# A change to a kernel

A Trainium2 kernel in raw Bass. Each change is traced through the code before it is run; then its result is given, and at the end why.

## The inputs

From the reference program:

~~~python
D_MODEL = 1024
BATCH = 1
SEQ = 256
DEPTH = 2
DEC_BATCH = 8
DEC_SEQ = 8
PAST_LEN = 2048
PAGE_SIZE = 128
N_A_LAYERS = DEPTH // 2
N_B_LAYERS = DEPTH - N_A_LAYERS
D_FF = 2816
CONV_W = 31
N_HEADS = 16
HEAD_DIM = D_MODEL // N_HEADS
N_KV = 4
GROUP = N_HEADS // N_KV
CMP_STRIDE = 16
L_CMP = 2 * CMP_STRIDE
CMP_HID = 128
SEL_BLK = 64
N_SELECT = 16
WINDOW = 512
W_BLK = 128
N_BAND = WINDOW // W_BLK + 1
SEL_QBLK = 16
N_KV_ROWS = 6
N_PAGED = 4
EPS = 1e-6
NEG = -1e30
FORCE = 1e9
F32 = jnp.float32
kernel_name = 'yoco_conformer_conv_nsa_step'
_drawn_inputs = setup_inputs
def setup_inputs(seed: int = 0) -> dict:
    key = jax.random.key(seed)
    ks = jax.random.split(key, 32)
    n_pages = PAST_LEN // PAGE_SIZE
    n_pool = (5 * DEC_BATCH * n_pages) // 4
    wbuf = min(WINDOW, PAST_LEN)
    def nrm(i, shape, scale=1.0):
        return jax.random.normal(ks[i], shape, F32) * scale
    page_table = jax.random.permutation(ks[3], n_pool)[:DEC_BATCH * n_pages]
    page_table = page_table.reshape(DEC_BATCH, n_pages).astype(jnp.int32)
    return {
        'x_prompt': nrm(0, (BATCH, SEQ, D_MODEL)),
        'x_sample': nrm(1, (DEC_BATCH, DEC_SEQ, D_MODEL)),
        'cache_kv': nrm(2, (n_pool, PAGE_SIZE, N_PAGED, N_KV, HEAD_DIM)),
        'page_table': page_table,
        'state_kv_win': nrm(4, (DEC_BATCH, wbuf, N_KV_ROWS - N_PAGED, N_KV, HEAD_DIM)),
        'state_conv': nrm(5, (N_A_LAYERS, DEC_BATCH, CONV_W - 1, D_MODEL), 0.5),
        'norm_g': 1.0 + nrm(6, (DEPTH, 3, D_MODEL), 0.02),
        'w_ff_in': nrm(7, (DEPTH, 2, D_MODEL, 2 * D_FF), D_MODEL ** -0.5),
        'w_ff_out': nrm(8, (DEPTH, 2, D_FF, D_MODEL), D_FF ** -0.5),
        'w_pw1': nrm(9, (N_A_LAYERS, D_MODEL, 2 * D_MODEL), D_MODEL ** -0.5),
        'w_dw': nrm(10, (N_A_LAYERS, CONV_W, D_MODEL), CONV_W ** -0.5),
        'b_dw': nrm(11, (N_A_LAYERS, D_MODEL), 0.01),
        'ln_g': 1.0 + nrm(12, (N_A_LAYERS, D_MODEL), 0.02),
        'ln_b': nrm(13, (N_A_LAYERS, D_MODEL), 0.01),
        'w_pw2': nrm(14, (N_A_LAYERS, D_MODEL, D_MODEL), D_MODEL ** -0.5),
        'g_kv': 1.0 + nrm(15, (D_MODEL,), 0.02),
        'w_kv': nrm(16, (D_MODEL, N_KV_ROWS * N_KV * HEAD_DIM), D_MODEL ** -0.5),
        'w_cmp1': nrm(17, (2, L_CMP, HEAD_DIM, CMP_HID), (L_CMP * HEAD_DIM) ** -0.5),
        'b_cmp1': nrm(18, (2, CMP_HID), 0.01),
        'w_cmp2': nrm(19, (2, CMP_HID, HEAD_DIM), CMP_HID ** -0.5),
        'b_cmp2': nrm(20, (2, HEAD_DIM), 0.01),
        'pe_cmp': nrm(21, (2, L_CMP, HEAD_DIM), 0.1),
        'w_qg': nrm(22, (N_B_LAYERS, D_MODEL, N_HEADS * HEAD_DIM + 3 * N_HEADS), D_MODEL ** -0.5),
        'w_o': nrm(23, (N_B_LAYERS, N_HEADS * HEAD_DIM, D_MODEL), (N_HEADS * HEAD_DIM) ** -0.5),
        'g_final': 1.0 + nrm(24, (D_MODEL,), 0.02),
    }
def setup_inputs(seed=0):
    import zlib
    import numpy as np
    out = dict(_drawn_inputs(seed))
    spreads = {}
    factors = {'b_dw': 4.247,
     'ln_g': 4.234,
     'ln_b': 8.0,
     'g_kv': 8.276,
     'b_cmp1': 59.328,
     'b_cmp2': 35.039,
     'g_final': 8.031,
     'pe_cmp': 6.192}
    for name, (base, spread) in spreads.items():
        noise = np.random.default_rng([zlib.crc32(name.encode()), seed]).standard_normal(out[name].shape)
        drawn = base * np.exp(spread * noise) if base else spread * noise
        out[name] = __import__('jax').numpy.asarray(drawn.astype(out[name].dtype))
    for name, factor in factors.items():
        out[name] = (out[name] * factor).astype(out[name].dtype)
    return out
~~~

## The kernel

This version passes the check below. Parts that the changes do not touch are left out, as marked.

~~~python
from contextlib import ExitStack
import numpy as np
import concourse.bass as bass
from concourse import mybir
from concourse.alu_op_type import AluOpType as ALU
ACT = mybir.ActivationFunctionType
F32 = mybir.dt.float32
F32R = mybir.dt.float32r
I32 = mybir.dt.int32
AX_X = mybir.AxisListType.X
P = 128
D = 1024
KT = D // P
SEQ = 256
NB = 8
NQ = 8
TS = NB * NQ
T = SEQ + TS
# ... lines 19 to 22 left out
NKV = 4
# ... lines 24 to 27 left out
NPAGE = 16
PAST = NPAGE * PAGE
NPOOL = 160
CS = 16
NCH = PAST // CS
NCP = SEQ // CS
# ... lines 34 to 47 left out
V_NORM, V_KV, V_FINAL, V_BDW, V_LNG, V_LNB = 0, 48, 56, 64, 72, 80
V_B1, V_B2, V_PE, V_ROWS = 88, 90, 91, 123
S_SEL, S_NEW, S_WIN, S_WNEW, S_CMP = 0, PAST, PAST + TS, PAST + TS + WIN, PAST + 2 * TS + WIN
S_COLS = S_CMP + P
CREDIT = 2
# ... lines 53 to 96 left out
class Phase:
# ... lines 98 to 101 left out
        self.end = self.base + n
    def upto(self, i, u, ahead=0):
        return i * 2 + (self.base + 2 * ahead + u + 1)
    def loaded(self, i, ahead=0):
# ... lines 106 to 116 left out
class Seen:
# ... lines 118 to 124 left out
    def wait(self, eng, sem, k=1):
        eng.wait_ge(sem, self.add(sem, k))
def program(nc, ins, outs, where):
    with ExitStack() as ctx:
        def sb(name, *shape, dt=F32):
            return ctx.enter_context(nc.sbuf_tensor(name, list(shape), dt))
        def both(name, n):
            with nc.sbuf_tensor(name + "_f32", [P, n], F32) as f:
                pass
            return f, sb(name + "_f32r", P, n, dt=F32R)
        def sem(name):
            return ctx.enter_context(nc.semaphore(name))
        const = sb("const", P, where["sel_bias"][0])
        xT = sb("xT", P, KT, T)
# ... lines 139 to 145 stand in the diff
        vcp = sb("vcp", NCP, 256)
        rows = sb("rows", P, 2, 6, 256)
        rowsS = sb("rowsS", TS, 6, 256)
        kT = sb("kT", P, 2, 2, T)
        w2 = sb("w2", P, 2, HD)
# ... lines 151 to 160 stand in the diff
        tmp = sb("tmp", P, 4, T)
        ptab = sb("ptab", P, NB, dt=I32)
        ptabf = sb("ptabf", P, NB)
        ptrow = sb("ptrow", 1, P, dt=I32)
        cidx = sb("cidx", P, NB * CS, dt=I32)
        cslot = sb("cslot", P, CS, dt=I32)
        gateP = sb("gateP", P, 2, 48)
# ... lines 168 to 173 left out
        PS = [PSA[:, i, :] for i in range(8)]
# ... lines 175 to 177 left out
        ident, meanm = cn("ident"), cn("mean")
# ... lines 179 to 181 left out
        def area(a, at, *shape):
            n = int(np.prod(shape))
            names = "abcd"[:len(shape)]
            return a[:, at:at + n].rearrange(f"p ({' '.join(names)}) -> p {' '.join(names)}",
                                             **dict(zip(names, shape))) if len(shape) > 1 else a[:, at:at + n]
# ... lines 187 to 204 left out
        xin = area(GF, 0, 3, D)
        full = area(GF, 0, KT, FULL_W)
        fullS = full[:, :, PROMPT_W:].rearrange("p k (b r) -> p k b r", b=NB)
        rowsf = rows[:, :, :, :].rearrange("p t c d -> p (t c d)")
        convS = rowsf[0:TS, 0:D]
        convP = rowsf[0:HIST, D:2 * D]
        hist = rowsf[0:120, 0:2 * D].rearrange("p (h d) -> p h d", h=2)
# ... lines 212 to 220 stand in the diff
        STGp = [area(GF, u * 4096, 8, 512) for u in range(2)]
        qT = area(GF, 8192, KT, T)
        w1p = area(GF, 8192 + KT * T, 2, 16, P)
        PT = area(GF, 8192 + KT * T, 23 * P)
        qbd = area(GF, 8192 + KT * T + 23 * P, 2, P)
        selb = area(HF, 0, PAST)
        KTb = area(SF, 0, 2, PAST)
        S = area(SF, 4096, S_COLS)
        KTw = area(SF, 4096 + S_COLS, 2, WIN)
        osb = tmp[:, 0, 0:256]
        ips = tmp[:, 1, 0:P]
        wst = [W[:, u, :].rearrange("p (r c) -> p r c", r=WR) for u in range(2)]
        oP = area(SF, 0, 2, 1024)
        SP_ = area(SF, 4104, 4, 528)
        PTp = area(SF, 4104 + 4 * 528, 2, 5, P)
# ... lines 236 to 242 stand in the diff
            gate_logits gate_sig gate_spread gate_out gate_mul dve_step
            qsl_ready p_scores p_biased p_max p_exp p_scaled p_turned p_PT p_out o_evac oP_turned oP_out
            win_stored attn_in
            kt_turned kt_out0 kt_out1 s_scores s_biased c_max c_exp c_scaled imp_sum imp_sumout imp_ready
            s_max s_exp s_scaled pt_turned pt_out o_ready o_copied o_turned o_out qbd_ready
            selb_loaded ptrow_loaded y_turned y_out pool_step""".split()
        m = {n: sem(n) for n in names}
        slab_loaded = [sem("slab_loaded0"), sem("slab_loaded1")]
        gathered = [sem("gathered0"), sem("gathered1")]
        half_used = [sem("half_used0"), sem("half_used1")]
        K_loaded, V_loaded, K_used, V_used = map(sem, ("K_loaded", "V_loaded", "K_used", "V_used"))
        win_loaded = [sem("win_loaded0"), sem("win_loaded1")]
        win_used = [sem("win_used0"), sem("win_used1")]
        SQ = 2 * KT
        OUTS_DOWN00 = FT + KT
# ... lines 258 to 263 stand in the diff
                with sp.Fori(0, ph.n // 2) as i:
                    for u in range(2):
                        sp.wait_ge(m["lo_ready"], ph.upto(i, u))
# ... lines 267 to 284 left out
            sp.dma_start(const[:, first], ins["const"][:, first]).then_inc(m["consts_loaded"], 16)
            sp.dma_start(xin[:, 0:2, :], ins["x_prompt"][0].rearrange("(t p) d -> p t d", p=P)) \
              .then_inc(m["x_loaded"], 16)
            sp.dma_start(xin[0:TS, 2, :], ins["x_sample"].rearrange("b t d -> (b t) d")).then_inc(m["x_loaded"], 16)
            def vload(row, n, src):
                sp.dma_start(vr[row:row + n, 0:P], src).then_inc(m["vecs_loaded"], 16)
# ... lines 291 to 296 left out
            for h in range(2):
                sp.dma_start(vr[V_B2:V_B2 + 1, h * HD:h * HD + HD], ins["b_cmp2"][0:1, :]).then_inc(m["vecs_loaded"], 16)
            vload(V_PE, 32, ins["pe_cmp"].rearrange("c (j s) d -> (c j) (s d)", s=2))
            wd = ins["w_dw"][0].rearrange("w (k p) -> (w k) p", p=P)
            for h in range(2):
                sp.dma_start(vr[0:124, P * (h + 1):P * (h + 2)], wd[124 * h:124 * h + 124]) \
                  .then_inc(m["vecs_loaded"], 16)
            ffn_up(0, 0)
            sp.dma_start(const[:, rest], ins["const"][:, rest]).then_inc(m["consts_loaded"], 16)
            pt = ins["page_table"]
            with nc.allow_non_contiguous_dma(reason="a table of 128 numbers"):
                for r in range(PAGE // CS):
                    sp.dma_start(ptab[r:P:PAGE // CS, :], pt.rearrange("b k -> k b")).then_inc(m["ptrow_loaded"], 16)
            sp.dma_start(ptrow[:, :], pt.rearrange("(a b) k -> a (b k)", a=1)).then_inc(m["ptrow_loaded"], 16)
            for h in range(2):
                sp.dma_start(hist[:, h, :], ins["state_conv"][0].rearrange("(h b) r d -> h (b r) d", h=2)[h]) \
                  .then_inc(m["hist_loaded"], 16)
            for c in range(2):
                sp.dma_start(w2[:, c, :], ins["w_cmp2"][c]).then_inc(m["misc_loaded"], 16)
            for g in range(NKV):
                sp.dma_start(b2v[0:1, g * HD:g * HD + HD], ins["b_cmp2"][1:2, :]).then_inc(m["misc_loaded"], 16)
            sp.dma_start(wg[:, :, :], ins["w_qg"][0][:, D:].rearrange("(k p) n -> p k n", p=P)) \
              .then_inc(m["misc_loaded"], 16)
# ... lines 320 to 326 left out
            sp.wait_ge(m["lo_ready"], PH["pw1"].end + CREDIT)
            for c in range(2):
                sp.dma_start(w1[:, c, :, :], ins["w_cmp1"][c].rearrange("(j s) d h -> (s d) j h", s=2)) \
                  .then_inc(m["w1_loaded"], 16)
            sp.wait_ge(m["kv_out"], 2 * NB)
            def wide(src):
                def load(i, u):
                    sp.dma_start(W256[u][RAW], src[:, :, bass.ds(i * 512 + u * 256, 256)]).then_inc(slab_loaded[u], 16)
# ... lines 335 to 340 left out
            def queries(i, u):
                for h in range(2):
                    for g in range(2):
                        sp.dma_start(W256[u][RAW][:, :, h * P + g * HD:h * P + g * HD + HD],
                                     wq[:, :, bass.ds(i * 512 + (g * 256 + (2 * u + h) * HD), HD)]) \
                          .then_inc(slab_loaded[u], 16)
            slabs("q", queries)
            sp.wait_ge(m["kv_stored"], 16)
            sp.wait_ge(m["evac_done"], OUTS_DOWN10 + CREDIT)
            for u in range(2):
                src = outs[2][0].rearrange("(n s) c g d -> n s (c g d)", s=CS)[:, 8 * u:8 * u + 8, 0:512]
# ... lines 352 to 386 stand in the diff
                for q in range(2):
                    for g in range(2):
                        sp.dma_start(W256[u][RAW][g * HD:g * HD + HD, q * NZ:q * NZ + NZ, :],
                                     wo[q, g, :, :, bass.ds(i * 512 + u * 256, 256)]).then_inc(slab_loaded[u], 16)
# ... lines 391 to 393 left out
        def pool_program(pool):
            pool.memset(eps[:, :], EPS).then_inc(m["pool_step"], 1)
            pool.memset(ones[:, :], 1.0).then_inc(m["pool_step"], 1)
            pool.memset(HF[:, 0:1], 0.0).then_inc(m["pool_step"], 1)
            pool.wait_ge(m["idx_ready"], 1)
            pool.wait_ge(m["evac_done"], OUTS_DOWN00 + CREDIT)
            pairs = cache.rearrange("n t (h c) g d -> (n t h) (c g d)", h=2)
            with pool.Fori(0, NB) as b:
                for u in range(2):
# ... lines 403 to 406 left out
                    pool.sem_inc(m["passed"], 1)
                    for s in range(8):
                        pool.indirect_dma_start(
                            out=STG[u][:, s, :], out_offset=None, in_=pairs,
                            in_offset=bass.IndirectOffsetOnAxis(ap=cslot[:, 8 * u + s:8 * u + s + 1], axis=0)) \
                            .then_inc(gathered[u], 16)
# ... lines 413 to 417 left out
            pool.dma_start(outs[6][0, 0], convP).then_inc(m["conv_stored"], 16)
            for b in range(NB):
                pool.dma_start(outs[7][0, b, HIST - NQ:, :], convS[b * NQ:b * NQ + NQ, :]) \
                    .then_inc(m["conv_stored"], 16)
            pool.wait_ge(m["evac_done"], OUTS_KV + CREDIT)
            flat = [outs[2][0].rearrange("(t p) c g d -> p t (c g d)", p=P),
                    outs[4][0].rearrange("(t p) c g d -> p t (c g d)", p=P)]
            for o, (c, n), done in zip(flat, ((0, 4), (4, 2)), (m["kv_stored"], m["stored"])):
                pool.dma_start(o, rows[:, :, c:c + n, :].rearrange("p t c d -> p t (c d)")).then_inc(done, 16)
            pool.dma_start(outs[3].rearrange("b t c g d -> (b t) (c g d)"),
                           rowsS[:, 0:4, :].rearrange("p c d -> p (c d)")).then_inc(m["stored"], 16)
            for b in range(NB):
# ... lines 430 to 435 stand in the diff
            pool.wait_ge(m["kv_stored"], 16)
            pool.wait_ge(m["conv_stored"], 16 * (NB + 1))
            pool.wait_ge(m["stored"], 16 * (2 + 2 + NB + 2))
        def pe_program(pe):
            seen = Seen()
            outs_ = [0]
            for s, n in ((m["slab_used"], CREDIT), (K_used, 1), (V_used, 1), (win_used[0], 1), (win_used[1], 1)):
                pe.sem_inc(s, n)
            def product(out, w, x, start, stop):
                pe.matmul(out, w[0], x[0], start=start, stop=False)
                pe.matmul(out, w[0], x[1], start=False, stop=False)
                return pe.matmul(out, w[1], x[0], start=False, stop=stop)
            def slabs(name, work, own_outs=True, first=None):
                ph, o = PH[name], outs_[0]
                def pair_of_slabs(i, first=None):
                    for u in range(2):
                        pe.wait_ge(m["lo_ready"], ph.upto(i, u) + CREDIT)
                        if own_outs:
                            pe.wait_ge(m["evac_done"], i * 2 + (o + u + 1))
                        work(i, u, first if u == 0 else None).then_inc(m["slab_used"], 1)
# ... lines 456 to 475 left out
            def down(name):
                ph, o = PH[name], outs_[0]
                def tile(i, u, gate_rows=None):
                    pe.wait_ge(m["evac_done"], i * 2 + (o + u + 1))
                    for h in range(2):
                        pe.wait_ge(m["lo_ready"], i * 4 + (ph.base + 2 * u + h + 1 + CREDIT))
                        if gate_rows and h:
                            pe.wait_ge(m["evac_done"], gate_rows)
# ... lines 484 to 487 left out
                        mm.then_inc(m["slab_used"], 1)
# ... lines 489 to 503 left out
            def channel_mean(ready):
                seen.wait(pe, *ready)
                pe.matmul(PS[4][:, 0:T], meanm, stat[:, 0, :], start=True, stop=True).then_inc(m["mean_ready"], 1)
            def rows_in():
                n = seen.add(m["h_ready"], KT) - KT
                return lambda k: pe.wait_ge(m["h_ready"], n + k + 1)
            def ffn(name, steps):
                if steps:
# ... lines 512 to 537 stand in the diff
                for g in range(2):
                    mm = pe.matmul(PS[0][g * HD:g * HD + HD, 0:2 * n], w2[:, 0, :], h4[:, g, :, :], start=True, stop=True)
                mm.then_inc(m["kv_ready"], 1)
                pe.wait_ge(m["gelu_ready"], b * 2 + 2)
                for g in range(NKV):
                    pe.matmul(PS[1][0:n, g * HD:g * HD + HD], ones[0:1, 0:n], b2v[0:1, g * HD:g * HD + HD],
                              start=True, stop=False)
                    mm = pe.matmul(PS[1][0:n, g * HD:g * HD + HD], hgel[:, 1, g * n:g * n + n], w2[:, 1, :],
                                   start=False, stop=True)
                mm.then_inc(m["kv_ready"], 1)
            pe.wait_ge(m["consts_loaded"], 16)
            pe.wait_ge(m["x_loaded"], 32)
# ... lines 550 to 553 left out
            pe.wait_ge(m["vecs_loaded"], 16 * 12)
            pe.wait_ge(m["turned_out"], 1)
            pe.transpose(PS[0][:, 0:V_ROWS], vr[0:V_ROWS, 0:P], ident[0:V_ROWS, 0:V_ROWS]).then_inc(m["turned"], 1)
# ... lines 557 to 562 left out
            pe.wait_ge(m["hist_loaded"], 32)
            pe.wait_ge(m["consts_loaded"], 32)
# ... lines 565 to 572 left out
            channel_mean((m["x_step"], SQ))
            slabs("pw1", gated, first=rows_in())
            pe.wait_ge(m["vnew_ready"], 1)
            for k in range(KT):
                b, c = k // 4, (k % 4) * P
                pe.transpose(PS[b][0:TS, c:c + P], vnew[:, k, :], ident)
# ... lines 579 to 593 stand in the diff
            ffn("01", SQ)
            channel_mean((m["x_step"], SQ))
            slabs("kv", kv, first=rows_in())
            pe.wait_ge(m["evac_done"], outs_[0] + CREDIT)
            for br in range(2):
                for q in range(2):
                    for t, (at, n) in enumerate(TOK_TILES):
                        src = rows[:, t, 2 + 2 * br, q * P:q * P + P] if t < 2 else rowsS[:, 2 + 2 * br, q * P:q * P + P]
# ... lines 602 to 612 left out
            for r in range(3):
                for k in range(KT):
                    mm = product(PS[6][0:NH, r * TS:r * TS + TS], [w[:, k, r * NH:r * NH + NH] for w in (wgh, wgl)],
                                 [x[:, k, SEQ:] for x in hR], k == 0, k == KT - 1)
            mm.then_inc(m["gate_logits"], 1)
            pe.wait_ge(m["gate_sig"], 2)
            pe.matmul(PS[7][:, 0:3 * TS], cn("head_rows", NH), gsig[:, :], start=True, stop=True) \
# ... lines 620 to 627 stand in the diff
                    return z * 4 + (16 * q + w + 1 - 4 * back)
                def scores(z, w):
                    g, t = w // 2, w % 2
# ... lines 631 to 641 left out
                def turn(z, back, w):
                    t = w % 2
                    pe.wait_ge(m["p_scaled"], unit(z, back, w))
                    if q or w or not isinstance(z, int) or z - back:
                        pe.wait_ge(m["p_PT"], unit(z, back, w) - 1)
                    for c in range(2 * (t + 1)):
                        br, k = c // (t + 1), c % (t + 1)
                        pe.transpose(PS[4][:, c * P:c * P + P], SP_[:, w, br * 256 + k * P:br * 256 + k * P + P], ident)
                    pe.transpose(PS[5][0:NCP, 0:P], SP_[:, w, 512:528], ident).then_inc(m["p_turned"], 1)
# ... lines 651 to 692 left out
                pe.sem_inc(m["passed"], 1)
# ... lines 694 to 783 left out
        def act_program(act):
            seen = Seen()
            def split(ph, i, u, ahead=0):
                act.wait_ge(slab_loaded[u], ph.loaded(i, ahead))
                act.wait_ge(m["slab_used"], ph.upto(i, u, ahead))
                act.activation(flat_slab[u][HI][:, 0:ph.cols], flat_slab[u][RAW][:, 0:ph.cols], ACT.Copy) \
                    .then_inc(m["hi_ready"], 1)
# ... lines 791 to 803 left out
            def glu(name, after, half, func):
                def work(i, u):
                    act.wait_ge(m["slab_used"], PH[name].upto(i, u) + CREDIT)
                    act.activation(tmp[:, u, :], PS[2 * u + half][:, 0:T], func).then_inc(m["act_glu"], 1)
                slabs(name, after, work)
            def root():
                act.activation(warm[:, :], eps[:, :], ACT.Sqrt)
                seen.wait(act, m["mean_ready"])
                act.activation(stat[:, 1, :], PS[4][:, 0:T], ACT.Sqrt, bias=eps[:, 0:1]).then_inc(m["std_ready"], 1)
            def rows_hi():
                for k in range(KT):
                    seen.wait(act, m["h_raw"])
                    act.activation(hR[0][:, k, :], tmp[:, k % 4, :], ACT.Copy).then_inc(m["h_hi"], 1)
            def ffn(name, after):
# ... lines 818 to 824 stand in the diff
                        loaded(t // 8)
                    src = halves[j // 4][0:n, 2 * (j % 4):2 * (j % 4) + 2, c * 256:c * 256 + 256]
# ... lines 827 to 844 stand in the diff
                                   bias=cst[:, c:c + 1]).then_inc(m["gelu_ready"], 1)
                act.wait_ge(m["kv_ready"], b * 2 + 1)
                act.activation(kout, PS[0][:, 0:2 * n].rearrange("p (q n) -> p q n", q=2), ACT.Identity,
                               bias=vecs[:, V_B2:V_B2 + 1]).then_inc(m["kv_out"], 1)
                act.wait_ge(m["kv_ready"], b * 2 + 2)
                act.activation(vout, PS[1][0:n, 0:256], ACT.Copy).then_inc(m["kv_out"], 1)
            act.sem_inc(m["rt_ready"], CREDIT)
            for u in range(2):
                act.sem_inc(half_used[u], CREDIT_H)
            for k in range(KT):
                act.wait_ge(m["turned"], k + 1)
                act.activation(xT[:, k, :], PS[k][:, 0:T], ACT.Copy).then_inc(m["turned_out"], 1)
            for i, (dst, n) in enumerate(((vecs[:, :], V_ROWS), (wdw[:, 0:124], 124), (wdw[:, 124:248], 124))):
                act.wait_ge(m["turned"], KT + 1 + i)
                act.activation(dst, PS[i][:, 0:n], ACT.Copy).then_inc(m["turned_out"], 1)
# ... lines 860 to 879 left out
            for h in range(2):
                act.activation(convS[:, 512 * h:512 * h + 512], PS[h][0:TS, :], ACT.Copy).then_inc(m["conv_rows"], 1)
                act.activation(convP[:, 512 * h:512 * h + 512], PS[2 + h][0:HIST, :], ACT.Copy) \
# ... lines 883 to 897 stand in the diff
            for u in range(2):
                split(PH["pw2"], 0, u)
            root()
            seen.wait(act, m["cen_ready"])
            def silu(k):
                act.activation(csum[:, k, :], csum[:, k, :], ACT.Silu, scale=vecs[:, V_LNG + k:V_LNG + k + 1],
                               bias=vecs[:, V_LNB + k:V_LNB + k + 1]).then_inc(m["h_raw"], 1)
            silu(0)
            for k in range(KT):
                if k < KT - 1:
                    silu(k + 1)
                seen.wait(act, m["h_raw"])
                act.activation(hR[0][:, k, :], csum[:, k, :], ACT.Copy).then_inc(m["h_hi"], 1)
# ... lines 911 to 916 left out
            for i in range(4):
                act.wait_ge(m["kT_turned"], i + 1)
                act.activation(kT[:, i // 2, i % 2, :], PS[4 + i][:, 0:T], ACT.Copy).then_inc(m["kT_out"], 1)
# ... lines 920 to 922 left out
            slabs("q", None)
            act.wait_ge(m["gate_logits"], 1)
            act.activation(gateP[:, :, :], PS[5][:, 0:96].rearrange("p (t n) -> p t n", t=2), ACT.Sigmoid) \
# ... lines 926 to 932 stand in the diff
                    act.wait_ge(m["p_max"], z * 4 + (16 * q + w + 1))
                    for r in range(3):
                        x = SP_[:, w, 512:528] if r == 0 else SP_[:, w, 256 * (r - 1):256 * (r - 1) + n]
                        e = act.activation(x, x, ACT.Exp, bias=small[:, w, r:r + 1],
                                           accum_out=small[:, w, 4 + r:5 + r] if r else None)
                    e.then_inc(m["p_exp"], 1)
                def probs(z, back, w):
# ... lines 940 to 943 left out
                    act.activation(PTp[0:NCP, v, 4, :], PS[5][0:NCP, 0:P], ACT.Copy).then_inc(m["p_PT"], 1)
# ... lines 945 to 954 left out
            for s, n in ((m["kt_out0"], 1), (m["pt_out"], CREDIT), (m["o_copied"], 1)):
                act.sem_inc(s, n)
            def probs_out(b, g):
                act.wait_ge(m["pt_turned"], b * 6 + (g + 1))
                if g == 0:
                    act.activation(PT[0:TS, 0:256], PS[5][0:TS, 0:256], ACT.Copy)
                    act.activation(PT[:, 256:384], PS[5][:, 256:384], ACT.Copy).then_inc(m["pt_out"], 1)
                else:
                    at = (3 + 4 * (g - 1)) * P
                    act.activation(PT[:, at:at + 512], PS[5 + g % 2][:, :], ACT.Copy).then_inc(m["pt_out"], 1)
            def batch_scores(b, last):
                def keys(r):
                    act.wait_ge(m["kt_turned"], b * 10 + (r + 1))
                    dst = KTb[:, r // 4, (r % 4) * 512:(r % 4) * 512 + 512] if r < 8 else KTw[:, r - 8, :]
                    act.activation(dst, PS[r % 2][:, :], ACT.Copy).then_inc(m["kt_out0"], 1)
# ... lines 970 to 1010 left out
        def dve_program(dve):
# ... lines 1012 to 1021 left out
                dve.tensor_tensor(lo, raw, hi, ALU.subtract).then_inc(m["lo_ready"], 1)
# ... lines 1023 to 1038 left out
                dve.tensor_tensor(tmp[:, 2 + slot, :], x, x, ALU.mult).then_inc(m["x_step"], 1)
                dve.wait_ge(m["x_step"], step + 1)
                dve.tensor_tensor(stat[:, 0, :], stat[:, 0, :], tmp[:, 2 + slot, :], ALU.add).then_inc(m["x_step"], 1)
# ... lines 1042 to 1052 left out
                    dve.scalar_tensor_tensor(x, PS[2 * u][:, 0:T], 0.5, x, ALU.mult, ALU.add).then_inc(m["evac_done"], 1)
# ... lines 1054 to 1070 left out
                    dve.tensor_tensor(t, PS[2 * u + 1][:, 0:T], tmp[:, u, :], ALU.mult).then_inc(m["gate_step"], 1)
                    dve.wait_ge(m["gate_step"], i * 4 + (g0 + 2 * u + 1))
                    dve.tensor_copy(hi, t).then_inc(m["gate_step"], 1)
                    dve.wait_ge(m["gate_step"], i * 4 + (g0 + 2 * u + 2))
                    dve.tensor_tensor(lo, t, hi, ALU.subtract).then_inc(m["evac_done"], 1)
# ... lines 1076 to 1082 left out
                    dve.tensor_tensor(x, PSA[:, 2 * u:2 * u + 2, 0:T], x, ALU.add).then_inc(m["evac_done"], 1)
# ... lines 1084 to 1111 left out
            for s, n in ((m["evac_done"], CREDIT), (m["lo_ready"], CREDIT)):
                dve.sem_inc(s, n)
# ... lines 1114 to 1129 left out
            dve.wait_ge(m["ptrow_loaded"], 16 * 9)
            dve.wait_ge(m["consts_loaded"], 16)
# ... lines 1132 to 1136 left out
            def conv_rows_in(i, u):
                dve.wait_ge(m["act_glu"], i * 2 + (glus[0] + u + 1))
                k = bass.ds(i * 2 + u, 1)
                dve.tensor_tensor(full[:, k, HIST:PROMPT_W].rearrange("p a t -> p (a t)"),
                                  PS[2 * u][:, 0:SEQ], tmp[:, u, 0:SEQ], ALU.mult)
                dve.tensor_tensor(fullS[:, k, :, HIST:].rearrange("p a b r -> p (a b) r"),
                                  PS[2 * u][:, SEQ:T].rearrange("p (b r) -> p b r", b=NB),
                                  tmp[:, u, SEQ:].rearrange("p (b r) -> p b r", b=NB), ALU.mult) \
# ... lines 1145 to 1155 stand in the diff
                        lambda tap: fullS[:, k, :, bass.ds(tap, NQ)])
            for k in range(KT):
                o1, i1, o2, i2 = conv_tiles(k)
                for o, x in ((o1, i1(0)), (o2, i2(0))):
                    dve.tensor_scalar(o, x, wdw[:, k:k + 1], vecs[:, V_BDW + k:V_BDW + k + 1], ALU.mult, ALU.add) \
# ... lines 1161 to 1174 left out
            dve.tensor_tensor(csum[:, :, :], csum[:, :, :], mu, ALU.subtract).then_inc(m["cen_ready"], 1)
# ... lines 1176 to 1183 left out
            dve.wait_ge(m["wg_hi"], 1)
# ... lines 1185 to 1191 left out
            dve.wait_ge(m["conv_stored"], 16 * (NB + 1))
# ... lines 1193 to 1195 left out
            def kv_rows(i, u):
# ... lines 1197 to 1199 left out
                dve.tensor_copy(rowsS[:, c, :].rearrange("p a n -> p (a n)"), PS[2 * u + 1][0:TS, 0:256]) \
                    .then_inc(m["evac_done"], 1)
            slabs("kv", "up10", kv_rows)
            ffn("10", V_NORM + 24, "q")
            root()
            norm(V_NORM + 32)
            def queries(i, u):
# ... lines 1207 to 1215 stand in the diff
            settle()
            dve.tensor_reduce(gateS[:, :, :], gm, AX_X, ALU.add).then_inc(m["gate_out"], 1)
            did(dve.memset(qsl[:, :, :], 0.0))
            settle()
            PSTEPS = 20
            pbase = steps[1]
            def queries_of(z, ahead):
                for g in range(2):
                    s = dve.tensor_copy(qsl[g * HD:g * HD + HD, g, :],
                                        qT[g * HD:g * HD + HD, bass.ds(z + ahead, 1), 0:SEQ].rearrange("p a t -> p (a t)"))
# ... lines 1226 to 1300 left out
            def batch_scores(b):
# ... lines 1302 to 1339 left out
                def chunk(c):
                    dve.wait_ge(m["s_scores"], b * 6 + (c + 1))
                    at = 512 * (c - 1)
                    dst, bias = (S[:, at:at + 512], selb[:, at:at + 512]) if c < 5 else \
# ... lines 1344 to 1349 left out
                dve.sem_inc(m["passed"], 1)
                did(dve.max(out=top8[:, 0, :], in_=imp[:, 0, :]))
                settle()
                dve.sem_inc(m["passed"], 1)
# ... lines 1354 to 1356 left out
                dve.sem_inc(m["passed"], 1)
                did(dve.max(out=top8[:, 1, :], in_=imp[:, 1, :]))
                settle()
                dve.sem_inc(m["passed"], 1)
# ... lines 1361 to 1440 left out
def kernel(**inputs):
# ... lines 1442 to 1450 left out
    outs = [nc.dram_tensor(f"out_{name}", list(shape), F32, kind="ExternalOutput").ap() for shape, name in _OUTS]
# ... lines 1452 to 1454 left out
~~~

## The check

Each version is built for the chip and then run in the instruction-level simulator with its race detector on. The run must end, and the outputs must be finite and agree with the reference within bounds. A version can fail by a data race, a semaphore race, a deadlock, NaN or inf, wrong values, a read of memory that it has not written, or a refusal by the build. The simulator fills memory that was never written with NaN and refuses most reads of bytes that still belong to an earlier tile.

## Change 1, to the kernel above

~~~diff
--- before.py
+++ after.py
@@ -139,7 +139,7 @@
         W = sb("W", P, 2, 2 * D)
         SF, SR = both("S", 8 * D)
         HF, HR = both("H", 2 * KT * T)
-        GF, GR = both("G", 14848)
+        GF, GR = both("G", 14968)
         kcT = sb("kcT", P, NB, 2, P)
         vc = sb("vc", P, NB, 256)
         kcTp = sb("kcTp", P, 2, NCP)
@@ -151,10 +151,12 @@
         b2v = sb("b2v", 1, 256)
         ones = sb("ones", 1, P)
         wg = sb("wg", P, KT, 48)
+        neg_ident = sb("neg_ident", P, P, dt=F32R)
+        pes = sb("pes", P, 32, 2, dt=F32R)
         wgh, wgl = sb("wgh", P, KT, 48, dt=F32R), sb("wgl", P, KT, 48, dt=F32R)
         vecs = sb("vecs", P, V_ROWS)
         wdw = sb("wdw", P, TAPS * KT)
-        cst = sb("cst", P, 2)
+        cst, cst_part = sb("cst", P, 2), sb("cst_part", P, 2)
         eps = sb("eps", P, 1)
         warm = sb("warm", P, 1)
         stat = sb("stat", P, 3, T)
@@ -212,9 +214,11 @@
         vr = rowsf[:, 2 * D:2 * D + 3 * P]
         STG = [area(GF, 4720 + u * 4096, 8, 512) for u in range(2)]
         w1 = W[:, :, :].rearrange("p c (j h) -> p c j h", h=P)
-        RT = area(SF, 0, 2, 2, 514)
-        hgel = area(SF, 2056, 2, 512)
-        RL = area(SF, 3080, 2, 512)
+        w1s = [area(SR, part * 4096, 2, 16, P) for part in range(2)]
+        RTs = area(HR, 0, 2, 2, 514), area(GR, 12912, 2, 2, 514)
+        RTp = area(HR, 0, 2, 2, 66), area(HR, KT * T, 2, 2, 66)
+        hgel = area(W[:, 1, :], 0, 2, 512)
+        RL = area(W[:, 1, :], 1024, 2, 512)
         vnew = stat[:, :, :].rearrange("p a t -> p (a t)")[:, 0:KT * TS].rearrange("p (k t) -> p k t", k=KT)
         pages = [area(GF, u * 4096, NPAGE, 256) for u in range(2)]
         kpg, vpg = pages
@@ -236,7 +240,7 @@
         qsl = area(SF, 4104 + 4 * 528 + 1280, 2, 256)
         yout = area(SF, 0, 3, D)
         PH = slab_phases()
-        names = """hi_ready lo_ready x_step gate_step h_raw h_hi w1_loaded w1p_loaded wg_hi cst_ready passed kv_stored conv_stored consts_loaded vecs_loaded x_loaded misc_loaded hist_loaded slab_used evac_done act_glu
+        names = """hi_ready lo_ready x_step gate_step h_raw h_hi w1_loaded w1p_loaded w1_high w1_low rt_high rt_low wg_hi cst_ready passed kv_stored conv_stored consts_loaded vecs_loaded x_loaded misc_loaded hist_loaded slab_used evac_done act_glu
             turned turned_out sq_ready ssum_ready mean_ready std_ready rstd_ready h_ready setup_done
             conv_step conv_init hist_out cen_ready idx_ready slot_ready rt_turned rt_ready rl_ready vnew_ready z_ready gelu_ready
             kv_ready kv_out conv_turned conv_rows stored kT_turned kT_out prow_loaded q_ready
@@ -258,6 +262,13 @@
         OUTS_KV = 2 * (FT + KT) + KT + 4 + 6
         OUTS_DOWN10 = OUTS_KV + FT + KT
         cache = ins["cache_kv"]
+        def load_pages(eng, b, c, page, used, loaded):
+            eng.wait_ge(used, b + 1)
+            eng.sem_inc(m["passed"], 1)
+            for k in range(NPAGE):
+                n = eng.value_load(ptrow[0:1, bass.ds(b * NPAGE + k, 1)], min_val=0, max_val=NPOOL - 1)
+                src = cache[bass.ds(n, 1), :, c, :, :].rearrange("a t g d -> t (a g d)")
+                eng.dma_start(page[:, k, :], src).then_inc(loaded, 16)
         def sp_program(sp):
             def slabs(name, load):
                 ph = PH[name]
@@ -352,35 +363,23 @@
                 sp.dma_start(STGp[u][0:NCP], src).then_inc(m["prow_loaded"], 16)
                 sp.dma_start(w1p[:, u, :, :], ins["w_cmp1"][u].rearrange("(j s) d h -> (s d) j h", s=2)) \
                   .then_inc(m["w1p_loaded"], 16)
+            sp.wait_ge(m["lo_ready"], PH["q"].end + CREDIT)
+            sp.wait_ge(m["kv_out"], 2 * (NB + 1))
             sp.wait_ge(m["gate_logits"], 2)
             sp.dma_start(selb, ins["const"][:, const.shape[1]:]).then_inc(m["selb_loaded"], 16)
-            sp.wait_ge(m["lo_ready"], PH["q"].end + CREDIT)
-            sp.wait_ge(m["kv_out"], 2 * (NB + 1))
             sp.wait_ge(m["ptrow_loaded"], 16 * 9)
-            def load_pages(b, c, page, used, loaded):
-                sp.wait_ge(used, b + 1)
-                sp.sem_inc(m["passed"], 1)
-                for k in range(NPAGE):
-                    n = sp.value_load(ptrow[0:1, bass.ds(b * NPAGE + k, 1)], min_val=0, max_val=NPOOL - 1)
-                    src = cache[bass.ds(n, 1), :, c, :, :].rearrange("a t g d -> t (a g d)")
-                    sp.dma_start(page[:, k, :], src).then_inc(loaded, 16)
             def load_keys(i, off):
                 b, u = i * 2 + off, off % 2
-                load_pages(b, 2, kpg, K_used, K_loaded)
+                load_pages(sp, b, 2, kpg, K_used, K_loaded)
                 sp.wait_ge(win_used[u], i + (off // 2 + 1))
                 sp.sem_inc(m["passed"], 1)
                 sp.dma_start(W[:, u, :], ins["state_kv_win"].rearrange("b (p r) c g d -> b p (r c g d)", r=WR)
                              [bass.ds(b, 1)].rearrange("a p c -> p (a c)")).then_inc(win_loaded[u], 16)
-            def load_values(i, off):
-                load_pages(i * 2 + off, 3, vpg, V_used, V_loaded)
             load_keys(0, 0)
             with sp.Fori(0, NB // 2 - 1) as i:
                 for u in range(2):
                     load_keys(i, u + 1)
-                    load_values(i, u)
             load_keys(NB // 2 - 1, 1)
-            for u in range(2):
-                load_values(NB // 2 - 1, u)
             sp.wait_ge(m["o_out"], 2 * NB)
             wo = ins["w_o"][0].rearrange("(q g z d) n -> q g d z n", q=2, g=2, z=NZ)
             def out_proj(i, u):
@@ -430,6 +429,10 @@
                 pool.dma_start(outs[5].rearrange("b t c g d -> b t (c g d)")[b, WIN - NQ:, :],
                                rowsS[b * NQ:b * NQ + NQ, 4:6, :].rearrange("p c d -> p (c d)")) \
                     .then_inc(m["stored"], 16)
+            pool.wait_ge(m["ptrow_loaded"], 16 * 9)
+            pool.wait_ge(m["kv_out"], 2 * (NB + 1))
+            with pool.Fori(0, NB) as b:
+                load_pages(pool, b, 3, vpg, V_used, V_loaded)
             pool.wait_ge(m["y_out"], 6)
             pool.dma_start(outs[0][0].rearrange("(t p) d -> p t d", p=P), yout[:, 0:2, :]).then_inc(m["stored"], 16)
             pool.dma_start(outs[1].rearrange("b t d -> (b t) d"), yout[0:TS, 2, :]).then_inc(m["stored"], 16)
@@ -512,26 +515,37 @@
                     channel_mean((m["x_step"], steps))
                 slabs("up" + name, gated, first=rows_in())
                 down("down" + name)
-            def compress(n, b, w1):
+            def compress(n, b, RT):
+                def turn(t):
+                    c = t % 2
+                    pe.wait_ge(m["rt_ready"], b * 16 + (t + 1))
+                    pe.wait_ge(m["rl_ready"], b * 16 + (t + 1))
+                    for g in range(NKV):
+                        tr = pe.matmul(PS[5 + c][:, g * n:g * n + n], RL[0:n, c, g * P:g * P + P], ident[0:n, 0:n],
+                                       start=g == 0, stop=g == 3, is_transpose=True)
+                    tr.then_inc(m["rt_turned"], 1)
+                def low_part(t):
+                    j, c = t // 2, t % 2
+                    pe.wait_ge(m["rt_high"], b * 16 + (t + 1))
+                    pe.matmul(PS[5 + c][:, 0:4 * n], neg_ident[:, :], RT[0][:, j % 2, c, 0:4 * n], start=False, stop=True,
+                              skip_group_check=True).then_inc(m["rt_low"], 1)
                 def first_layer(t):
                     j, c = t // 2, t % 2
                     pe.wait_ge(m["rt_ready"], b * 16 + (t + 1 + CREDIT))
-                    z = PS[(7, 4)[c]]
-                    pe.matmul(z[:, 0:4 * n], w1[:, c, j, :], RT[:, j % 2, c, 0:4 * n], start=j == 0, stop=False)
-                    mm = pe.matmul(z[:, 0:4 * n], w1[:, c, 8 + j, :], RT[:, j % 2, c, 1:4 * n + 1],
-                                   start=False, stop=j == 7)
+                    z = PS[(7, 4)[c]][:, 0:4 * n]
+                    for h in range(2):
+                        mm = product(z, [w[:, c, 8 * h + j, :] for w in w1s], [x[:, j % 2, c, h:4 * n + h] for x in RT],
+                                     t < 2 and h == 0, j == 7 and h == 1)
                     if t >= 14:
                         mm.then_inc(m["z_ready"], 1)
                 for t in range(16):
-                    j, c = t // 2, t % 2
-                    pe.wait_ge(m["rt_ready"], b * 16 + (t + 1))
-                    pe.wait_ge(m["rl_ready"], b * 16 + (t + 1))
-                    for g in range(NKV):
-                        tr = pe.transpose(PS[5 + c][:, g * n:g * n + n], RL[0:n, c, g * P:g * P + P],
-                                          ident[0:n, 0:n])
-                    tr.then_inc(m["rt_turned"], 1)
+                    turn(t)
                     if t:
-                        first_layer(t - 1)
+                        low_part(t - 1)
+                    if t > 1:
+                        first_layer(t - 2)
+                low_part(15)
+                first_layer(14)
                 first_layer(15)
                 pe.wait_ge(m["gelu_ready"], b * 2 + 1)
                 h4 = hgel[:, 0, 0:4 * n].rearrange("p (q g n) -> p g q n", q=2, g=2)
@@ -579,15 +593,16 @@
                 mm = pe.transpose(PS[2 + b][0:HIST, c:c + P], full[:, k, PROMPT_W - HIST:PROMPT_W], ident)
             mm.then_inc(m["conv_turned"], 1)
             pe.wait_ge(m["conv_rows"], 4)
-            pe.wait_ge(m["w1_loaded"], 32)
+            pe.wait_ge(m["w1_low"], 1)
             pe.wait_ge(m["misc_loaded"], 16 * 7)
             for c in range(2):
                 for j in range(16):
-                    mm = pe.matmul(PS[3][:, 256 + c:257 + c], w1[:, c, j, :],
-                                   vecs[:, V_PE + 16 * c + j:V_PE + 16 * c + j + 1], start=j == 0, stop=j == 15)
+                    for part in range(2):
+                        mm = pe.matmul(PS[3][:, 2 * c:2 * c + 2], w1s[part][:, c, j, :], pes[:, 16 * c + j, :],
+                                       start=j == 0 and part == 0, stop=j == 15 and part == 1)
             mm.then_inc(m["turned"], 1)
             with pe.Fori(0, NB) as b:
-                compress(P, b, w1)
+                compress(P, b, RTs)
             channel_mean((m["ssum_ready"], 1))
             channel_mean((m["ssum_ready"], 1))
             slabs("pw2", pair, first=rows_in())
@@ -620,8 +635,8 @@
                 .then_inc(m["gate_spread"], 1)
             pe.wait_ge(m["evac_done"], outs_[0] + CREDIT)
             pe.wait_ge(m["gate_out"], 1)
-            pe.wait_ge(m["w1p_loaded"], 32)
-            compress(NCP, NB, w1p)
+            pe.wait_ge(m["w1_low"], 2)
+            compress(NCP, NB, RTp)
             pe.wait_ge(m["kv_out"], 2 * (NB + 1))
             for q in range(2):
                 def unit(z, back, w):
@@ -818,7 +833,7 @@
                 rows_hi()
                 glu("up" + name, "down" + name, 0, ACT.Silu)
                 slabs("down" + name, after)
-            def compress(n, b, kout, vout, loaded, halves):
+            def compress(n, b, kout, vout, loaded, halves, RT):
                 def relay(t):
                     j, c = t // 2, t % 2
                     if t % 8 == 0:
@@ -827,18 +842,26 @@
                     s = act.activation(RL[0:n, c, :].rearrange("p (g s d) -> p s g d", g=NKV, s=2),
                                        src.rearrange("p s (g d) -> p s g d", g=NKV), ACT.Copy)
                     s.then_inc(m["rl_ready"], 1)
+                def low_part(t):
+                    j, c = t // 2, t % 2
+                    act.wait_ge(m["rt_low"], b * 16 + (t + 1))
+                    act.activation(RT[1][:, j % 2, c, 0:4 * n], PS[5 + c][:, 0:4 * n], ACT.Copy) \
+                        .then_inc(m["rt_ready"], 1)
                 relay(0)
                 relay(1)
                 for t in range(16):
                     j, c = t // 2, t % 2
                     act.wait_ge(m["rt_turned"], b * 16 + (t + 1))
-                    act.activation(RT[:, j % 2, c, 0:4 * n], PS[5 + c][:, 0:4 * n], ACT.Copy) \
-                        .then_inc(m["rt_ready"], 1)
+                    act.activation(RT[0][:, j % 2, c, 0:4 * n], PS[5 + c][:, 0:4 * n], ACT.Copy) \
+                        .then_inc(m["rt_high"], 1)
+                    if t:
+                        low_part(t - 1)
                     if t < 14:
                         relay(t + 2)
                     if t in (6, 14):
                         act.wait_ge(m["rl_ready"], b * 16 + (8 + 8 * (t // 14)))
                         act.sem_inc(half_used[t // 14], 1)
+                low_part(15)
                 for c in range(2):
                     act.wait_ge(m["z_ready"], b * 2 + (c + 1))
                     act.activation(hgel[:, c, 0:4 * n], PS[(7, 4)[c]][:, 0:4 * n], ACT.Gelu_apprx_tanh,
@@ -883,15 +906,24 @@
                     .then_inc(m["conv_rows"], 1)
             act.wait_ge(m["misc_loaded"], 16 * 7)
             act.activation(wgh[:, :, :], wg[:, :, :], ACT.Copy).then_inc(m["wg_hi"], 1)
+            act.wait_ge(m["w1_loaded"], 32)
+            for c in range(2):
+                act.activation(w1s[0][:, c, :, :], w1[:, c, :, :], ACT.Copy).then_inc(m["w1_high"], 1)
+            act.activation(pes[:, :, 0], vecs[:, V_PE:V_PE + 32], ACT.Copy)
+            act.activation(neg_ident[:, :], ident, ACT.Copy, scale=-1.0).then_inc(m["w1_high"], 1)
             act.wait_ge(m["turned"], KT + 8)
             for c in range(2):
-                act.activation(cst[:, c:c + 1], PS[3][:, 256 + c:257 + c], ACT.Identity,
+                act.activation(cst_part[:, c:c + 1], PS[3][:, 2 * c:2 * c + 1], ACT.Identity,
                                bias=vecs[:, V_B1 + c:V_B1 + c + 1]).then_inc(m["cst_ready"], 1)
-            act.wait_ge(m["cst_ready"], 2)
+                act.wait_ge(m["cst_ready"], 2 * c + 1)
+                act.activation(cst[:, c:c + 1], PS[3][:, 2 * c + 1:2 * c + 2], ACT.Identity,
+                               bias=cst_part[:, c:c + 1]) \
+                    .then_inc(m["cst_ready"], 1)
+            act.wait_ge(m["cst_ready"], 4)
             with act.Fori(0, NB) as b:
                 compress(P, b, kcT[:, bass.ds(b, 1), :, :].rearrange("p a q n -> p (a q) n"),
                          vc[:, bass.ds(b, 1), :].rearrange("p a n -> p (a n)"),
-                         lambda u: act.wait_ge(gathered[u], b * 128 + 128), STG)
+                         lambda u: act.wait_ge(gathered[u], b * 128 + 128), STG, RTs)
             seen.wait(act, m["mean_ready"])
             seen.wait(act, m["cen_ready"])
             act.activation(sq[:, :, :], csum[:, :, :], ACT.Square).then_inc(m["sq_ready"], 1)
@@ -926,7 +958,9 @@
                 .then_inc(m["gate_sig"], 1)
             act.wait_ge(m["gate_logits"], 2)
             act.activation(gsig[:, :], PS[6][0:NH, 0:3 * TS], ACT.Sigmoid).then_inc(m["gate_sig"], 1)
-            compress(NCP, NB, kcTp[:, :, :], vcp[:, :], lambda u: act.wait_ge(m["prow_loaded"], 32), STGp)
+            act.wait_ge(m["w1p_loaded"], 32)
+            act.activation(w1s[0][:, :, :, :], w1p[:, :, :, :], ACT.Copy).then_inc(m["w1_high"], 1)
+            compress(NCP, NB, kcTp[:, :, :], vcp[:, :], lambda u: act.wait_ge(m["prow_loaded"], 32), STGp, RTp)
             for q in range(2):
                 def exps(z, w):
                     n = P * (w % 2 + 1)
@@ -1145,11 +1179,17 @@
                     .then_inc(m["evac_done"], 1)
             slabs("pw1", None, conv_rows_in)
             glus[0] += KT
-            dve.memset(RT[:, :, :, 4 * P:4 * P + 2], 0.0)
+            for x in (area(HF, 0, 2, 2, 514), area(GF, 12912, 2, 2, 514)):
+                dve.memset(x[:, :, :, 4 * P:4 * P + 2], 0.0)
             dve.wait_ge(m["evac_done"], outs_[0] + CREDIT)
             dve.wait_ge(m["hist_out"], 4)
             dve.tensor_copy(vnew.rearrange("p k (b r) -> p k b r", b=NB), fullS[:, :, :, HIST:]) \
                 .then_inc(m["vnew_ready"], 1)
+            for c in range(2):
+                dve.wait_ge(m["w1_high"], c + 1)
+                dve.tensor_tensor(w1s[1][:, c, :, :], w1[:, c, :, :], w1s[0][:, c, :, :], ALU.subtract)
+            dve.wait_ge(m["w1_high"], 3)
+            dve.tensor_tensor(pes[:, :, 1], vecs[:, V_PE:V_PE + 32], pes[:, :, 0], ALU.subtract).then_inc(m["w1_low"], 1)
             def conv_tiles(k):
                 return (csum[:, k, 0:SEQ], lambda tap: full[:, k, bass.ds(tap, SEQ)],
                         csum[:, k, SEQ:].rearrange("p (b r) -> p b r", b=NB),
@@ -1207,9 +1247,12 @@
                 dve.tensor_scalar(qT[:, bass.ds(i * 4 + 2 * u, 2), :], PSA[:, 2 * u:2 * u + 2, 0:T], QSCALE, None,
                                   ALU.mult).then_inc(m["evac_done"], 1)
             slabs("q", None, queries)
-            dve.memset(RT[:, :, :, 4 * NCP:4 * NCP + 2], 0.0)
             dve.wait_ge(m["evac_done"], outs_[0] + CREDIT)
             dve.wait_ge(m["gate_spread"], 1)
+            for x in (area(HF, 0, 2, 2, 66), area(HF, KT * T, 2, 2, 66)):
+                dve.memset(x[:, :, :, 4 * NCP:4 * NCP + 2], 0.0)
+            dve.wait_ge(m["w1_high"], 4)
+            dve.tensor_tensor(w1s[1][:, :, :, :], w1p[:, :, :, :], w1s[0][:, :, :, :], ALU.subtract).then_inc(m["w1_low"], 1)
             gm = tmp[:, 1, 0:3 * TS].rearrange("p (n q) -> p n q", q=NQ)
             own = cn("own_query").rearrange("p (a q) -> p a q", a=1).broadcast_to([P, 3 * NB, NQ])
             did(dve.tensor_tensor(gm, PS[7][:, 0:3 * TS].rearrange("p (n q) -> p n q", q=NQ), own, ALU.mult))
~~~

### Trace

1. The hunks in order.
- `GF, GR` grows from 14848 to 14968 columns.
- New tiles: `neg_ident`, `pes` and `cst_part`.
- `RT` leaves SF. `w1s` takes two parts of 4096 columns in SR; `RTs` takes HR 0 and GR 12912; `RTp` takes HR 0 and HR KT*T; `hgel` and `RL` move into `W[:, 1, :]`.
- New semaphores: `w1_high`, `w1_low`, `rt_high`, `rt_low`.
- `load_pages` takes an engine; value pages move from SP to Pool; the `selb` load moves behind `kv_out`.
- PE `compress` is split into turn, low_part and first_layer (banks 4 to 7); the `cst` product moves to PS[3] columns 0 to 3.
- ACT and DVE build the high and low parts, with new pads and new waits.

2. Space. Growth per partition is 480 + 512 + 256 + 8 = 1256 bytes. Many tiles are left out, so the total cannot be formed. `RTs[1]` holds 2·2·514 = 2056 columns, and 12912 + 2056 = 14968 fits exactly. STG ends at 4720 + 8192 = 12912, so it touches but does not overlap.

3. Does the new bank 5/6 pipeline deadlock? Take t=0: `rt_ready` starts at CREDIT=2, relays 0 and 1 are done, and turn(0) sets `rt_turned`=1. ACT copies the high part (`rt_high`=1) and relays 2. PE does turn(1) (needs `rt_ready` 2), then low_part(0) on `rt_high` 1. ACT at t=1 copies high, waits `rt_low` 1, and writes the low part (`rt_ready`=3). PE turn(2) needs 3. At t=8, turn(8) needs `rt_ready` 9 = 2 + lows 0..6, which ACT finishes at its t=7. At the end, first_layer(14) needs 17 and first_layer(15) needs 18, supplied by lows 14 and 15. It closes.

4. Is a slot overwritten early? High copy t reuses the slot of t-4. It waits on turn(t), which PE issues after first_layer(t-3); the Trainium skill's TensorE page states that matmuls complete in program order. Bank 5+c is retransposed only once `rt_ready` shows low_part(t-2) copied. Both close.

5. Does `start=False` subtract correctly? Transpose g=0 has `start=g == 0`, which clears the bank's bits; g=1..3 overwrite their clear columns and set them. An fp32 transpose sets its bits, per the Trainium skill's PSUM page. Then `neg_ident` times the high part adds, leaving x minus high. `skip_group_check=True` covers the add after the stop. Values close; whether g=1..3 are accepted without a start of their own cannot be told from these lines.

6. Sample stage, SR. `w1s[0]` replaces the pw1 slabs. ACT's `glu` has waited on `slab_used` through pw1's last tile, so PE has finished with them. DVE subtracts after `w1_high` 1 and 2, and `pes` after 3; PE waits on `w1_low` 1, and DVE is a FIFO. RL overwrites `w1` in `W[:, 1, :]` only after `cst_ready` 4, which follows PE's product, hence `w1_low`. pw2 loads into W wait on `kv_out` 2*NB. All close.

7. Pads in the sample stage. The memset in HF follows `slabs("pw1", None, conv_rows_in)`, whose waits on `act_glu` imply PE has read hR. `csum` is defined in left-out lines, so its separation from HR 0..2055 cannot be checked here.

8. `cst`. c=0 raises `cst_ready` to 1, waits 1, raises to 2; c=1 goes to 3, waits 3, raises to 4. Columns 2c and 2c+1 are the products with the high and low parts of pe, both added. The second start clears bits, not data. Closes.

9. Prompt stage, RTp and `selb`. Pads in HF are written after `gate_spread`, so the gate matmuls have read hR. `selb` occupies HF 0..2047 and overlaps RTp, but its load now waits on `kv_out` 2*(NB+1). Closes.

10. Prompt stage, SR. `w1s[1]` is `area(SR, 4096, 2, 16, P)`, that is columns 4096..8191. Who else writes there during `compress(NCP, NB, RTp)`? SF and SR are the same bytes, by `both`. The line `qsl = area(SF, 4104 + 4 * 528 + 1280, 2, 256)` gives a start of 4104 + 2112 + 1280 = 7496 and an end of 8008. Relative to 4096 this is 3400..3911, so c=1, offsets 1352..1863: the tail of `w1s[1][:, 1, 10]`, all of 11 to 13, and the head of 14. The old RT, hgel and RL ended at 4104, so they did not reach `qsl`.

11. When is `qsl` written? DVE's order is: the subtraction with `.then_inc(m["w1_low"], 1)`, the `gm` multiply, `settle()`, `dve.tensor_reduce(gateS...)` with `gate_out`, then `did(dve.memset(qsl[:, :, :], 0.0))`. The only wait printed between is `settle()`, a helper also used around DVE's own steps and tied to no compress progress here.

12. When is `w1s[1]` read? PE waits `gate_out` 1 and `w1_low` 2, then runs compress. first_layer with c=1 reads `w[:, c, 8 * h + j, :]`: index 11 is h=1, j=3, at t=7; index 10 is h=1, j=2, at t=5. These come after several round trips of turn, high and low. `gate_out` is released by the reduce, one instruction before the memset, so nothing orders the memset and PE's reads. Would a wait on `kv_out` close it? None stands on DVE before the memset. In practice zeros land first and the low weights of those taps are lost, by the zeros alone only a small error in value, but `queries_of` then copies `qT` over part of them; the unordered write against a read is there on every schedule.

13. Pool values. Pool waits `ptrow_loaded` and `kv_out` 2*(NB+1), so STGp[1], which overlaps `vpg`, has been consumed. `V_used` starts at 1 from PE, and `used, b + 1` paces the loads. `passed` has no printed waiter. Closes.

14. Weighing. The pipeline, credits and aliases of the sample stage hold. The prompt stage puts the low weights over `qsl`, which DVE clears without waiting for PE. The detector should report this write against the matmul's weight reads before any output is compared; wrong values would rank behind it, and a refusal over the group flags is the remaining alternative.

Verdict before the run: it fails with a data race (chance of passing: 4 in 100).

### Result

The version read memory that it had not written, or went out of bounds.

~~~text
RuntimeError: Attempt to read data for sbuf tensor H_f32r (id: 12) accessed memory that's potentially conflicting with
  - H_f32 (line 132, 
~~~

## Trying a fix

The message, cut after `line 132,`, refuses a read of `H_f32r` on bytes that belong to `H_f32`. Both names cover the same bytes. DVE clears the pads through `area(HF, ...)` and `area(GF, ...)`, yet `first_layer` reads `RT` through HR and GR: with h=1, `h:4 * n + h` is columns 1 to 512, and ACT writes only 0 to 511. Column 512 is the pad. The changed memset loops set this off. A repair must write all four pads through `RTs` and `RTp`; subtracting `ident` from itself gives float32r zeros in the `tensor_tensor` form that the kernel already uses. The same slip stands in SF: `qsl` is cleared over `w1s[1]`, which PE reads as SR, the race of steps 10 to 12. A DVE wait on `kv_out` orders it.

~~~diff
--- before.py
+++ after.py
@@ -1180,6 +1180,7 @@
             slabs("pw1", None, conv_rows_in)
             glus[0] += KT
-            for x in (area(HF, 0, 2, 2, 514), area(GF, 12912, 2, 2, 514)):
-                dve.memset(x[:, :, :, 4 * P:4 * P + 2], 0.0)
+            pad = ident[:, 0:8].rearrange("p (a b c) -> p a b c", a=2, b=2)
+            for x in RTs:
+                dve.tensor_tensor(x[:, :, :, 4 * P:4 * P + 2], pad, pad, ALU.subtract)
             dve.wait_ge(m["evac_done"], outs_[0] + CREDIT)
             dve.wait_ge(m["hist_out"], 4)
@@ -1250,6 +1251,6 @@
             dve.wait_ge(m["evac_done"], outs_[0] + CREDIT)
             dve.wait_ge(m["gate_spread"], 1)
-            for x in (area(HF, 0, 2, 2, 66), area(HF, KT * T, 2, 2, 66)):
-                dve.memset(x[:, :, :, 4 * NCP:4 * NCP + 2], 0.0)
+            for x in RTp:
+                dve.tensor_tensor(x[:, :, :, 4 * NCP:4 * NCP + 2], pad, pad, ALU.subtract)
             dve.wait_ge(m["w1_high"], 4)
             dve.tensor_tensor(w1s[1][:, :, :, :], w1p[:, :, :, :], w1s[0][:, :, :, :], ALU.subtract).then_inc(m["w1_low"], 1)
@@ -1259,4 +1260,5 @@
             settle()
             dve.tensor_reduce(gateS[:, :, :], gm, AX_X, ALU.add).then_inc(m["gate_out"], 1)
+            dve.wait_ge(m["kv_out"], 2 * (NB + 1))
             did(dve.memset(qsl[:, :, :], 0.0))
             settle()
~~~

The pads now belong to the names that PE reads, and their value is exactly zero. `qsl` is cleared only after the prompt compress has ended; that compress needs nothing of DVE past `gate_out` and `w1_low`, so the wait closes no cycle. No tile is added. The risks are left-out aliases such as `csum`, another step on shared SF, and the accuracy of the split products. The printed order speaks for a pass. Chance of passing: 76 in 100.

The patched version passed the check.

The run confirms the pads and, with them in place, finds nothing further; the patched version was not run on a chip. For the pads the program writes the same zeros to the same bytes, by another instruction and under the other name, so there the patch only quiets the check. The `qsl` wait cures the unordered write, though no run tested it alone.

## Why change 1 failed

The rule comes from the check and the message: of bytes last written under one name of an aliased pair, most reads under the other are refused. Before the change, `RT` was one view, `area(SF, 0, 2, 2, 514)`, and pads, copies and matmuls all went through it. That the h=1 matmul of `first_layer(0)` is the first reader is likely. By the code's addresses a chip would find zeros in the pads either way, so for this fault only the checker objects.

The trace in hindsight. Step 9 closed wrongly, and step 7 stopped short of the same question. Step 7 took "The memset in HF follows `slabs("pw1", None, conv_rows_in)`" and, apart from leaving `csum` open, tested only whether PE had finished with hR; step 9 did the same for the pads written after the wait on `gate_spread`. Both assumed that a write through HF serves a read through HR. Step 10 even states that the two S tensors are the same bytes, yet nothing asked under which name. Step 14 carries the error on: it says the aliases of the sample stage hold, which is where the pads are first read, and it names a data race and a refusal over the group flags but no refused read.



The `qsl` finding of steps 10 to 12 recounts correctly: 7496 to 8007, taps 10 to 14 of c=1. Step 12's "only a small error in value" misses the same rule: `qsl` is cleared through SF and `w1s[1]` is read through SR, so in this simulator such a read after the memset would be refused too. No run showed it, because the first run stopped earlier. The patched version adds `dve.wait_ge(m["kv_out"], 2 * (NB + 1))` before that memset, which orders it after the compression, so that fault is absent there.

To carry over. When a change moves a buffer within an aliased pair, count the columns that each read spans, and check that the last write of every one of them before the read, pads and memsets included, went through the name that the read uses.
